# Seven-product (Winograd) matrix multiply for the PLE gate projection, with the FFN output kept in the Winograd operand layout

A Trainium2 kernel in Tile, reviewed for correctness before it was run.

## The reference

~~~python
import jax, jax.numpy as jnp
from jax import lax
import numpy as np
D_MODEL = 1024
BATCH = 1
SEQ = 512
DEPTH = 2
N_MIXERS = 2
MLA_HEADS = 8
MLA_Q_LORA = 256
MLA_KV_LORA = 256
MLA_NOPE = 128
MLA_ROPE = 64
MLA_V = 128
ROPE_THETA = 10000.0
Q_BLOCK = 128
HGRN_HEADS = 8
HGRN_DK = D_MODEL // HGRN_HEADS
HGRN_DV = D_MODEL // HGRN_HEADS
HGRN_CHUNK = 64
D_FF = ((8 * D_MODEL // 3 + 255) // 256) * 256
D_PLE = 256
LN_EPS = 1e-5
RMS_EPS = 1e-6
DEEPNORM_ALPHA = (2 * DEPTH) ** 0.25
DEEPNORM_BETA = (8 * DEPTH) ** -0.25
N_MLA_LAYERS = (DEPTH + N_MIXERS - 1) // N_MIXERS
N_HGRN_LAYERS = DEPTH // N_MIXERS
kernel_name = 'hybrid_mla_hgrn2_deepnorm_ple'
def layer_norm(x, g, b):
    xf = x.astype(jnp.float32)
    mu = jnp.mean(xf, axis=-1, keepdims=True)
    var = jnp.mean(jnp.square(xf - mu), axis=-1, keepdims=True)
    y = (xf - mu) * lax.rsqrt(var + LN_EPS) * g.astype(jnp.float32) + b.astype(jnp.float32)
    return y.astype(x.dtype)
def rms_norm(x, g):
    xf = x.astype(jnp.float32)
    y = xf * lax.rsqrt(jnp.mean(jnp.square(xf), axis=-1, keepdims=True) + RMS_EPS) * g.astype(jnp.float32)
    return y.astype(x.dtype)
def rope_tables(positions):
    inv_freq = ROPE_THETA ** (-jnp.arange(0, MLA_ROPE, 2, dtype=jnp.float32) / MLA_ROPE)
    ang = positions.astype(jnp.float32)[..., None] * inv_freq
    return jnp.cos(ang), jnp.sin(ang)
def apply_rope(t, cos, sin):
    half = t.shape[-1] // 2
    t1, t2 = t[..., :half], t[..., half:]
    out = jnp.concatenate([t1 * cos - t2 * sin, t2 * cos + t1 * sin], axis=-1)
    return out.astype(t.dtype)
def mla_mixer(x, cos, sin, w_dqkv, q_norm, kv_norm, w_uq, w_ukv, w_o):
    B, S, _ = x.shape
    H = MLA_HEADS
    down = x @ w_dqkv
    c_q = rms_norm(down[..., :MLA_Q_LORA], q_norm)
    c_kv = rms_norm(down[..., MLA_Q_LORA:MLA_Q_LORA + MLA_KV_LORA], kv_norm)
    k_rope = apply_rope(down[..., MLA_Q_LORA + MLA_KV_LORA:], cos, sin)
    q = (c_q @ w_uq).reshape(B, S, H, MLA_NOPE + MLA_ROPE)
    q_nope = q[..., :MLA_NOPE]
    q_rope = apply_rope(q[..., MLA_NOPE:], cos[:, :, None, :], sin[:, :, None, :])
    kv = (c_kv @ w_ukv).reshape(B, S, H, MLA_NOPE + MLA_V)
    k_nope, v = kv[..., :MLA_NOPE], kv[..., MLA_NOPE:]
    nblk = S // Q_BLOCK
    scale = (MLA_NOPE + MLA_ROPE) ** -0.5
    kpos = jnp.arange(S, dtype=jnp.int32)
    qpos = kpos.reshape(nblk, Q_BLOCK)
    def to_blocks(t):
        return jnp.moveaxis(t.reshape((B, nblk, Q_BLOCK) + t.shape[2:]), 1, 0)
    def attend(blk):
        qn, qr, qp = blk
        s = (jnp.einsum('bqhd,bkhd->bhqk', qn, k_nope)
             + jnp.einsum('bqhr,bkr->bhqk', qr, k_rope)).astype(jnp.float32) * scale
        s = jnp.where(kpos[None, None, None, :] <= qp[None, None, :, None], s, -jnp.inf)
        w = jax.nn.softmax(s, axis=-1).astype(v.dtype)
        return jnp.einsum('bhqk,bkhd->bqhd', w, v)
    o = lax.map(attend, (to_blocks(q_nope), to_blocks(q_rope), qpos))
    o = jnp.moveaxis(o, 0, 1).reshape(B, S, H * MLA_V)
    return o @ w_o
def hgrn2_mixer(x, lb, w_in, out_norm, w_o):
    B, S, _ = x.shape
    H, DK, DV, C = HGRN_HEADS, HGRN_DK, HGRN_DV, HGRN_CHUNK
    proj = x @ w_in
    q = jax.nn.silu(proj[..., :H * DK].astype(jnp.float32)).reshape(B, S, H, DK)
    f = proj[..., H * DK:2 * H * DK].astype(jnp.float32).reshape(B, S, H, DK)
    v = proj[..., 2 * H * DK:2 * H * DK + H * DV].astype(jnp.float32).reshape(B, S, H, DV)
    gate = proj[..., 2 * H * DK + H * DV:]
    lb = lb.reshape(H, DK)
    log_f = jnp.logaddexp(jnp.log(lb), jnp.log1p(-lb) + jax.nn.log_sigmoid(f))
    k = (1.0 - lb) * jax.nn.sigmoid(-f)
    n = S // C
    def to_chunks(t):
        return t.reshape(B, n, C, H, t.shape[-1]).transpose(1, 0, 3, 2, 4)
    causal = jnp.tril(jnp.ones((C, C), dtype=bool))
    def step(state, chunk):
        qc, kc, gc, vc = chunk
        G = jnp.cumsum(gc, axis=2)
        inter = jnp.einsum('bhtd,bhde->bhte', qc * jnp.exp(G), state)
        diff = G[:, :, :, None, :] - G[:, :, None, :, :]
        decay = jnp.exp(jnp.where(causal[:, :, None], diff, -jnp.inf))
        A = jnp.einsum('bhtd,bhsd,bhtsd->bhts', qc, kc, decay)
        intra = jnp.einsum('bhts,bhse->bhte', A, vc)
        G_last = G[:, :, -1:, :]
        new_state = (jnp.exp(G_last[:, :, 0, :])[..., None] * state
                     + jnp.einsum('bhsd,bhse->bhde', kc * jnp.exp(G_last - G), vc))
        return new_state, inter + intra
    s0 = jnp.zeros((B, H, DK, DV), jnp.float32)
    _, o = lax.scan(step, s0, (to_chunks(q), to_chunks(k), to_chunks(log_f), to_chunks(v)))
    o = o.transpose(1, 0, 3, 2, 4).reshape(B, S, H, DV)
    o = rms_norm(o, out_norm.reshape(H, DV))
    o = o * jax.nn.silu(gate.astype(jnp.float32)).reshape(B, S, H, DV)
    return o.reshape(B, S, H * DV).astype(x.dtype) @ w_o
def swiglu_ffn(x, w_in, w_down):
    h = x @ w_in
    g, u = h[..., :D_FF], h[..., D_FF:]
    return (jax.nn.silu(g) * u) @ w_down
def setup_inputs(seed: int = 0) -> dict:
    key = jax.random.key(seed)
    ks = jax.random.split(key, 24)
    def w(k, shape, fan_in, scale=1.0):
        return jax.random.normal(k, shape, jnp.float32) * (fan_in ** -0.5) * scale
    def gain(k, shape):
        return 1.0 + 0.05 * jax.random.normal(k, shape, jnp.float32)
    def bias(k, shape):
        return 0.02 * jax.random.normal(k, shape, jnp.float32)
    NM, NH = N_MLA_LAYERS, N_HGRN_LAYERS
    return {
        'x': jax.random.normal(ks[0], (BATCH, SEQ, D_MODEL), jnp.float32),
        'p': jax.random.normal(ks[1], (DEPTH, BATCH, SEQ, D_PLE), jnp.float32),
        'positions': jnp.tile(jnp.arange(SEQ, dtype=jnp.int32)[None, :], (BATCH, 1)),
        'mla_w_dqkv': w(ks[2], (NM, D_MODEL, MLA_Q_LORA + MLA_KV_LORA + MLA_ROPE), D_MODEL),
        'mla_q_norm': gain(ks[3], (NM, MLA_Q_LORA)),
        'mla_kv_norm': gain(ks[4], (NM, MLA_KV_LORA)),
        'mla_w_uq': w(ks[5], (NM, MLA_Q_LORA, MLA_HEADS * (MLA_NOPE + MLA_ROPE)), MLA_Q_LORA),
        'mla_w_ukv': w(ks[6], (NM, MLA_KV_LORA, MLA_HEADS * (MLA_NOPE + MLA_V)), MLA_KV_LORA),
        'mla_w_o': w(ks[7], (NM, MLA_HEADS * MLA_V, D_MODEL), MLA_HEADS * MLA_V, DEEPNORM_BETA),
        'hgrn_w_in': w(ks[8], (NH, D_MODEL, 2 * HGRN_HEADS * HGRN_DK + 2 * HGRN_HEADS * HGRN_DV), D_MODEL),
        'hgrn_lb_logits': 0.1 * jax.random.normal(ks[9], (DEPTH, HGRN_HEADS * HGRN_DK), jnp.float32),
        'hgrn_out_norm': gain(ks[10], (NH, HGRN_HEADS * HGRN_DV)),
        'hgrn_w_o': w(ks[11], (NH, HGRN_HEADS * HGRN_DV, D_MODEL), HGRN_HEADS * HGRN_DV, DEEPNORM_BETA),
        'ffn_w_in': w(ks[12], (DEPTH, D_MODEL, 2 * D_FF), D_MODEL),
        'ffn_w_down': w(ks[13], (DEPTH, D_FF, D_MODEL), D_FF, DEEPNORM_BETA),
        'ln_mix_g': gain(ks[14], (DEPTH, D_MODEL)),
        'ln_mix_b': bias(ks[15], (DEPTH, D_MODEL)),
        'ln_ffn_g': gain(ks[16], (DEPTH, D_MODEL)),
        'ln_ffn_b': bias(ks[17], (DEPTH, D_MODEL)),
        'ple_w_proj': w(ks[18], (DEPTH, D_PLE, D_MODEL), D_PLE),
        'ple_w_gate': w(ks[19], (DEPTH, D_MODEL, D_MODEL), D_MODEL),
    }
def reference(x, p, positions, mla_w_dqkv, mla_q_norm, mla_kv_norm, mla_w_uq, mla_w_ukv, mla_w_o,
              hgrn_w_in, hgrn_lb_logits, hgrn_out_norm, hgrn_w_o, ffn_w_in, ffn_w_down,
              ln_mix_g, ln_mix_b, ln_ffn_g, ln_ffn_b, ple_w_proj, ple_w_gate):
    cos, sin = rope_tables(positions)
    lb_soft = jax.nn.softmax(hgrn_lb_logits.astype(jnp.float32), axis=0)
    lower_bounds = jnp.cumsum(lb_soft, axis=0) - lb_soft[0:1]
    for i in range(DEPTH):
        j = i // N_MIXERS
        if i % N_MIXERS == 0:
            h = mla_mixer(x, cos, sin, mla_w_dqkv[j], mla_q_norm[j], mla_kv_norm[j],
                          mla_w_uq[j], mla_w_ukv[j], mla_w_o[j])
        else:
            h = hgrn2_mixer(x, lower_bounds[i], hgrn_w_in[j], hgrn_out_norm[j], hgrn_w_o[j])
        x = layer_norm(DEEPNORM_ALPHA * x + h, ln_mix_g[i], ln_mix_b[i])
        x = layer_norm(DEEPNORM_ALPHA * x + swiglu_ffn(x, ffn_w_in[i], ffn_w_down[i]), ln_ffn_g[i], ln_ffn_b[i])
        x = x + jax.nn.sigmoid(x @ ple_w_gate[i]) * (p[i] @ ple_w_proj[i])
    return x
_drawn_inputs = setup_inputs
def setup_inputs(seed=0):
    import zlib
    import numpy as np
    out = dict(_drawn_inputs(seed))
    spreads = {}
    factors = {'mla_q_norm': 8.0, 'mla_kv_norm': 8.0, 'hgrn_lb_logits': 8.0, 'hgrn_out_norm': 6.011}
    for name, (base, spread) in spreads.items():
        noise = np.random.default_rng([zlib.crc32(name.encode()), seed]).standard_normal(out[name].shape)
        drawn = base * np.exp(spread * noise) if base else spread * noise
        out[name] = __import__('jax').numpy.asarray(drawn.astype(out[name].dtype))
    for name, factor in factors.items():
        out[name] = (out[name] * factor).astype(out[name].dtype)
    return out
~~~

## The kernel before

This version passed the check below.

Parts that the change does not touch are left out, as marked.

~~~python
import math
from contextlib import ExitStack
import numpy as np
import concourse.bacc as bacc
import concourse.bass as bass
import concourse.tile as tile
from concourse import mybir
from concourse._compat import with_exitstack
from concourse.bass_utils import run_bass_kernel_spmd
from concourse.masks import make_identity
F32 = mybir.dt.float32
F32R = mybir.dt.float32r
BF16 = mybir.dt.bfloat16
I32 = mybir.dt.int32
U8 = mybir.dt.uint8
AF = mybir.ActivationFunctionType
ALU = mybir.AluOpType
AX = mybir.AxisListType
P = 128
S = 512
D = 1024
NT = S // P
KC = D // P
DEPTH = 2
H = 8
NOPE = 128
ROPE = 64
HALF = ROPE // 2
DFF = 2816
NF = DFF // P
LN_EPS = 1e-5
RMS_EPS = 1e-6
ALPHA = (2 * DEPTH) ** 0.25
SM_SCALE = (NOPE + ROPE) ** -0.5
NLEV = 7
NEG = -1e30
T2 = 4
MID_BUFS = {"ma": 5, "mb": 5}
SLOTS = 14
PSUM_BUFS = {"ps": 3, "sc": 2, "tp": 2, "wg": 1}
def _turn_words(e):
    from decimal import Decimal, getcontext
    getcontext().prec = 60
    pi = Decimal("3.14159265358979323846264338327950288419716939937510582097494")
    t = (Decimal(2) ** e) / (2 * pi)
    t -= t.to_integral_value(rounding="ROUND_HALF_EVEN")
    out = []
    for bits in (12, 24, 36):
        w = (t * 2 ** bits).to_integral_value(rounding="ROUND_HALF_EVEN") / Decimal(2) ** bits
        out.append(float(w))
        t -= w
    return out
def pair_view(u, v):
    assert u.ap == v.ap
    return bass.AP(u.tensor, u.offset, [u.ap[0], (v.offset - u.offset, 2), *u.ap[1:]])
class Rows:
    def __init__(self, b, dt=F32):
        self.z = [b.slot([P, 2, D], dt) for _ in range(NT // 2)]
    def __call__(self, t, cols=slice(None)):
        return self.z[t // 2][:, t % 2, cols]
class Pair:
    def __init__(self, b):
        self.b = b
        self.z = [[b.slot([P, 4, S], F32R) for _ in range(2)] for _ in range(KC // 4)]
    def __call__(self, kc, cols=slice(None)):
        return [z[:, kc % 4, cols] for z in self.z[kc // 4]]
    def sink(self, t, n, ps):
        hi, lo = (z[:, :, t * P:(t + 1) * P] for z in self.z[n])
        self.b.split(hi, lo, ps)
class Winograd:
    def __init__(self, b):
        self.b = b
        two = lambda: [b.slot([P, 2, 4, 256], F32R) for _ in range(2)]
        self.a1, self.s13, self.s24 = two(), two(), two()
        self.a2 = [b.slot([P, 2, 4, 256], F32R) for _ in range(2)]
        self.raw = [b.mid([P, 4, 256]) for _ in range(2)]
        self.at = {}
    def __call__(self, name):
        if name in ("A21", "A22"):
            z = self.a2[name == "A22"]
            return z[:, 0], z[:, 1]
        z, n = {"A11": (self.a1, 0), "A12": (self.a1, 1), "S1": (self.s13, 0), "S3": (self.s13, 1),
                "S2": (self.s24, 0), "S4": (self.s24, 1)}[name]
        return z[0][:, n], z[1][:, n]
    def sink(self, t, n, ps):
        b, nc = self.b, self.b.nc
        cs = slice(t % 2 * P, t % 2 * P + P)
        if t < 2:
            b.split(self.a1[0][:, n, :, cs], self.a1[1][:, n, :, cs], ps)
            nc.scalar.activation(self.raw[n][:, :, cs], ps, AF.Copy)
            return
        b.split(self.a2[n][:, 0, :, cs], self.a2[n][:, 1, :, cs], ps)
        if n == 0:
            a21 = b.small([P, 4, P], tag="t2", bufs=T2)
            nc.scalar.activation(a21, ps, AF.Copy)
            sx = b.mid([P, 2, 4, P], tag="mb")
            nc.vector.tensor_tensor(out=sx[:, 1], in0=self.raw[0][:, :, cs], in1=ps, op=ALU.subtract)
            self.at[t] = a21, sx
            return
        a21, sx = self.at.pop(t)
        sy = b.mid([P, 2, 4, P], tag="mb")
        nc.vector.tensor_tensor(out=sx[:, 0], in0=ps, in1=a21, op=ALU.add)
        nc.vector.tensor_tensor(out=sy[:, 0], in0=ps, in1=sx[:, 1], op=ALU.subtract)
        nc.vector.tensor_tensor(out=sy[:, 1], in0=self.raw[1][:, :, cs], in1=sy[:, 0], op=ALU.subtract)
        b.split(self.s13[0][:, :, :, cs], self.s13[1][:, :, :, cs], sx)
        b.split(self.s24[0][:, :, :, cs], self.s24[1][:, :, :, cs], sy)
class Builder:
    def __init__(self, ctx, tc, ins, out):
        self.tc, self.nc, self.i, self.out = tc, tc.nc, ins, out
        pool = lambda name, **kw: ctx.enter_context(tc.tile_pool(name=name, **kw))
        self.cst = pool("cst", bufs=1)
        self.big = pool("big", bufs=SLOTS)
        self.wp = pool("wp", bufs=5)
        self.t4 = pool("t4", bufs=4)
        self.sm = pool("sm", bufs=4)
        self.ps = pool("ps", bufs=4, space=bass.MemoryType.PSUM)
        self.n = 0
        self.pend = []
    def nm(self, s):
        self.n += 1
        return f"{s}_{self.n}"
    def bank(self, tag="ps"):
        return self.ps.tile([P, 512], F32, tag=tag, bufs=PSUM_BUFS[tag], name=self.nm(tag))
    def slot(self, shape, dt=F32):
        return self.big.tile(shape, dt, tag="big", bufs=SLOTS, name=self.nm("big"))
    def mid(self, shape, dt=F32, tag="ma"):
        return self.t4.tile(shape, dt, tag=tag, bufs=MID_BUFS[tag], name=self.nm(tag))
    def small(self, shape, dt=F32, tag="sm", bufs=4):
        return self.sm.tile(shape, dt, tag=tag, bufs=bufs, name=self.nm(tag))
    def split(self, hi, lo, src, eng=None):
        self.nc.scalar.activation(hi, src, AF.Copy)
        (eng or self.nc.vector).tensor_tensor(out=lo, in0=src, in1=hi.bitcast(F32), op=ALU.subtract)
    def split_dma(self, hi, lo, raw, src):
        self.nc.scalar.activation(hi, raw, AF.Copy)
        self.nc.scalar.activation(lo, hi.bitcast(F32), AF.Copy, scale=-1.0)
        self.nc.gpsimd.dma_start(lo, src, accum_op=ALU.add)
    def unit(self, src, pool=False):
        raw = self.wp.tile([P, 1024], F32, tag="raw", bufs=3, name=self.nm("raw"))
        self.nc.sync.dma_start(raw, src)
        hi = self.wp.tile([P, 1024], F32R, tag="whi", bufs=5, name=self.nm("whi"))
        lo = self.wp.tile([P, 1024], F32R, tag="wlo", bufs=5, name=self.nm("wlo"))
        self.split(hi, lo, raw, self.nc.gpsimd if pool else None)
        return hi, lo
    def mm3(self, ps, a, b, start, stop, more=False):
        mm = self.nc.tensor.matmul
        mm(ps, a[0], b[0], start=start, stop=False, skip_group_check=more)
        mm(ps, a[0], b[1], start=False, stop=False, skip_group_check=more)
        mm(ps, a[1], b[0], start=False, stop=stop, skip_group_check=more)
    def rstd(self, src, mul, eps, n):
        nc = self.nc
        v = self.small([P, n], tag="rv")
        nc.vector.tensor_scalar(out=v, in0=src, scalar1=mul, scalar2=eps, op0=ALU.mult, op1=ALU.add)
        r = self.small([P, n], tag="rr")
        nc.gpsimd.tensor_tensor(out=r, in0=v, in1=self.mhalf[:, :n], op=ALU.pow)
        return r
    def consts(self):
        nc, cst = self.nc, self.cst
        warm = self.small([P, 1], tag="warm", bufs=1)
        nc.vector.memset(warm, 0.0)
        nc.scalar.activation(warm, warm, AF.Sin)
        self.mhalf = cst.tile([P, 8], F32, name="mhalf")
        nc.vector.memset(self.mhalf, -0.5)
        self.ident = cst.tile([P, P], F32, name="ident")
        make_identity(nc, self.ident)
        self.identb = cst.tile([P, P], BF16, name="identb")
        nc.vector.tensor_copy(self.identb, self.ident)
        self.cmask = cst.tile([P, P], BF16, name="cmask")
        nc.vector.memset(self.cmask, 0.0)
        nc.gpsimd.affine_select(out=self.cmask, in_=self.cmask, pattern=[[-1, P]], compare_op=ALU.is_ge,
                                fill=NEG, base=0, channel_multiplier=1)
        self.cmask_r = cst.tile([P, P], BF16, name="cmask_r")
        nc.vector.memset(self.cmask_r, 0.0)
        nc.gpsimd.affine_select(out=self.cmask_r, in_=self.cmask_r, pattern=[[1, P]], compare_op=ALU.is_ge,
                                fill=NEG, base=0, channel_multiplier=-1)
        self.lmask = cst.tile([P, NLEV, 2, P // 2], U8, name="lmask")
        self.lb = cst.tile([P, H], F32, name="lb")
        self.oml = cst.tile([P, H], F32, name="oml")
    def load_small(self):
        nc = self.nc
        pos = self.small([P, NT], I32, tag="posi", bufs=1)
        nc.sync.dma_start(pos, self.i["positions"])
        invf = self.small([P, HALF], tag="invf", bufs=1)
        nc.sync.dma_start(invf, self.i["inv_freq"])
        lg = self.small([P, DEPTH, H], tag="lg", bufs=1)
        nc.sync.dma_start(lg, self.i["lb_logits"])
        self.rope_tables(pos, invf)
        self.lower_bounds(lg)
    def rope_tables(self, pos, invf):
        v = self.nc.vector
        W = [P, NT, HALF]
        cs = self.mid([P, 2, NT, HALF], tag="mb")
        self.cos, self.sin = cs[:, 0], cs[:, 1]
        tmp = self.mid([P, 5, NT, HALF])
        posf = self.small([P, NT], tag="posf", bufs=1)
        v.tensor_copy(posf, pos)
        rem, acc, pc, prod, frac = (tmp[:, k] for k in range(5))
        v.tensor_tensor(out=rem, in0=posf[:, :, None].broadcast_to(W), in1=invf[:, None, :].broadcast_to(W), op=ALU.mult)
        first = True
        for e in (20, 8, -4):
            magic = 1.5 * 2.0 ** (23 + e)
            v.tensor_scalar(out=pc, in0=rem, scalar1=magic, scalar2=magic, op0=ALU.add, op1=ALU.subtract)
            v.tensor_tensor(out=rem, in0=rem, in1=pc, op=ALU.subtract)
            c = [w * 2.0 ** -e for w in _turn_words(e)]
            v.tensor_scalar(out=prod, in0=pc, scalar1=c[0], scalar2=None, op0=ALU.mult)
            v.tensor_scalar(out=frac, in0=prod, scalar1=1.5 * 2.0 ** 23, scalar2=1.5 * 2.0 ** 23, op0=ALU.add, op1=ALU.subtract)
            v.tensor_tensor(out=prod, in0=prod, in1=frac, op=ALU.subtract)
            if first:
                v.tensor_copy(acc, prod)
            else:
                v.tensor_tensor(out=acc, in0=acc, in1=prod, op=ALU.add)
            first = False
            for w in c[1:]:
                v.scalar_tensor_tensor(out=acc, in0=pc, scalar=w, in1=acc, op0=ALU.mult, op1=ALU.add)
        v.scalar_tensor_tensor(out=acc, in0=rem, scalar=1.0 / (2 * math.pi), in1=acc, op0=ALU.mult, op1=ALU.add)
        lim = 0.49999997
        for dst, shift in ((self.cos, 0.25), (self.sin, 0.0)):
            v.tensor_scalar(out=prod, in0=acc, scalar1=shift, scalar2=None, op0=ALU.add)
            v.tensor_scalar(out=frac, in0=prod, scalar1=1.5 * 2.0 ** 23, scalar2=1.5 * 2.0 ** 23, op0=ALU.add, op1=ALU.subtract)
            v.tensor_tensor(out=prod, in0=prod, in1=frac, op=ALU.subtract)
            v.tensor_scalar(out=prod, in0=prod, scalar1=lim, scalar2=-lim, op0=ALU.min, op1=ALU.max)
            self.nc.scalar.activation(dst, prod, AF.Sin, scale=2 * math.pi)
    def lower_bounds(self, lg):
        v = self.nc.vector
        t = lambda tag: self.small([P, H], tag=tag, bufs=1)
        mx, e, s = t("lb_m"), self.small([P, DEPTH, H], tag="lb_e", bufs=1), t("lb_s")
        v.tensor_tensor(out=mx, in0=lg[:, 0], in1=lg[:, 1], op=ALU.max)
        v.tensor_tensor(out=e, in0=lg, in1=mx[:, None, :].broadcast_to([P, DEPTH, H]), op=ALU.subtract)
        self.nc.scalar.activation(e, e, AF.Exp)
        v.tensor_tensor(out=s, in0=e[:, 0], in1=e[:, 1], op=ALU.add)
        v.reciprocal(s, s)
        v.tensor_tensor(out=e, in0=e, in1=s[:, None, :].broadcast_to([P, DEPTH, H]), op=ALU.mult)
        v.tensor_tensor(out=s, in0=e[:, 0], in1=e[:, 1], op=ALU.add)
        v.tensor_tensor(out=self.lb, in0=s, in1=e[:, 0], op=ALU.subtract)
        v.tensor_scalar(out=self.oml, in0=self.lb, scalar1=-1.0, scalar2=1.0, op0=ALU.mult, op1=ALU.add)
    def to_feat(self, src, sink, t, n):
        ps = self.bank("tp")
        for c in range(4):
            self.nc.tensor.transpose(out=ps[:, c * P:(c + 1) * P], in_=src[:, c * P:(c + 1) * P], identity=self.ident)
        sink(t, n, ps.rearrange("p (c t) -> p c t", t=P))
    def defer(self, *args):
        self.pend.append(args)
    def flush(self):
        for args in self.pend:
            self.to_feat(*args)
        self.pend = []
    def ln_params(self, idx, slot=False):
        if slot:
            z = self.slot([P, 2, D])
        gb = (z[:, 0], z[:, 1]) if slot else (self.mid([P, D]), self.mid([P, D]))
        for n in range(2):
            self.nc.sync.dma_start(gb[n], self.i["ln"][2 * idx + n])
        return gb
    def ln_half(self, x, t, n, ps, st):
        xs = x(t, slice(n * 512, (n + 1) * 512))
        self.nc.vector.scalar_tensor_tensor(out=xs, in0=xs, scalar=ALPHA, in1=ps, op0=ALU.mult, op1=ALU.add,
                                            accum_out=st[:, n:n + 1])
    def ln_finish(self, x, t, st, gb, sink):
        nc, v = self.nc, self.nc.vector
        junk = self.small([P, D], BF16, tag="t2", bufs=T2)
        v.tensor_tensor(out=st[:, 2:3], in0=st[:, 0:1], in1=st[:, 1:2], op=ALU.add)
        v.tensor_scalar(out=st[:, 2:3], in0=st[:, 2:3], scalar1=-1.0 / D, scalar2=None, op0=ALU.mult)
        nc.scalar.activation(junk, x(t), AF.Square, bias=st[:, 2:3], accum_out=st[:, 3:4])
        r = self.rstd(st[:, 3:4], 1.0 / D, LN_EPS, 1)
        for n in range(2):
            sl = slice(n * 512, (n + 1) * 512)
            xs = x(t, sl)
            v.scalar_tensor_tensor(out=xs, in0=xs, scalar=st[:, 2:3], in1=gb[0][:, sl], op0=ALU.add, op1=ALU.mult)
        for n in range(2):
            sl = slice(n * 512, (n + 1) * 512)
            xs = x(t, sl)
            v.scalar_tensor_tensor(out=xs, in0=xs, scalar=r, in1=gb[1][:, sl], op0=ALU.mult, op1=ALU.add)
            self.defer(xs, sink, t, n)
    def new_stats(self):
        return self.small([P, 4], tag="lnst", bufs=6)
    def rows(self, lhs, units, consume, cut=()):
        for t in range(NT):
            n = 256 if t in cut else 512
            for c in range(0, 512, n):
                ps = self.bank()[:, :n]
                for u, w in enumerate(units):
                    for k in range(2):
                        kc = 2 * u + k
                        a = lhs(kc, slice(t * P, (t + 1) * P))
                        b = [z[:, k * 512 + c:k * 512 + c + n] for z in w]
                        self.mm3(ps, a, b, kc == 0, kc == KC - 1)
                self.flush()
                consume(t, slice(c, c + n), ps)
    def out_proj(self, lhs, src, x, ln):
        xT = Winograd(self)
        gb = self.ln_params(ln)
        st = [self.new_stats() for _ in range(NT)]
        self.rows(lhs, [self.unit(src[0, u]) for u in range(4)], lambda t, c, ps: self.ln_half(x, t, 0, ps, st[t]))
        def fin(t, c, ps):
            self.ln_half(x, t, 1, ps, st[t])
            self.ln_finish(x, t, st[t], gb, xT.sink)
        self.rows(lhs, [self.unit(src[1, u], u % 2 == 0) for u in range(4)], fin)
        return xT
    def gate_up(self, l, xT):
        nc, v = self.nc, self.nc.vector
        win = self.i["ffn_w_in"][l]
        hT = []
        N = 256
        def prep(j):
            ra, rb = (self.wp.tile([P, 1024], F32, tag="raw", bufs=3, name=self.nm("raw")) for _ in range(2))
            nc.sync.dma_start(ra, win[j, 0])
            nc.sync.dma_start(rb, win[j, 1])
            wt = lambda tag: self.wp.tile([P, 1024], F32R, tag=tag, bufs=5, name=self.nm(tag))
            h1, l1 = wt("whi"), wt("wlo")
            self.split_dma(h1, l1, ra, win[j, 0])
            ta, tb = self.mid([P, 1024]), self.mid([P, 1024])
            lo, up = slice(0, 512), slice(512, 1024)
            v.tensor_tensor(out=ta[:, up], in0=rb[:, up], in1=rb[:, lo], op=ALU.subtract)
            v.tensor_tensor(out=ta[:, lo], in0=rb[:, lo], in1=ra[:, lo], op=ALU.subtract)
            v.tensor_tensor(out=tb[:, lo], in0=ta[:, up], in1=ra[:, lo], op=ALU.add)
            v.tensor_tensor(out=tb[:, up], in0=tb[:, lo], in1=ra[:, up], op=ALU.subtract)
            b22 = self.mid([P, 2, 512], F32R)
            self.split_dma(b22[:, 0], b22[:, 1], rb[:, up], win[j, 1][:, up])
            h2, l2 = wt("whi"), wt("wlo")
            self.split(h2, l2, ta)
            h3, l3 = self.mid([P, 1024], F32R, "mb"), self.mid([P, 1024], F32R, "mb")
            self.split(h3, l3, tb)
            return {"B11": (h1[:, lo], l1[:, lo]), "B21": (h1[:, up], l1[:, up]), "B22": (b22[:, 0], b22[:, 1]),
                    "T1": (h2[:, lo], l2[:, lo]), "T3": (h2[:, up], l2[:, up]),
                    "T2": (h3[:, lo], l3[:, lo]), "T4": (h3[:, up], l3[:, up])}
        def product(ps, s, t, more=False):
            for kc in range(4):
                self.mm3(ps[:, :N], [z[:, kc * P:(kc + 1) * P] for z in t], [z[:, kc] for z in s],
                         kc == 0 and not more, kc == 3, more)
        def out(j):
            if j < 20 and j % 4 == 0:
                hT.append(self.slot([P, 4, S]))
            elif j == 20:
                hT.append(self.mid([P, 2, S]))
            return hT[j // 4][:, j % 4]
        def plain(h, w, half):
            ps = [self.bank(), self.bank()]
            for q in range(2):
                for kc in range(KC):
                    self.mm3(ps[q][:, :N], [z[:, kc * P:(kc + 1) * P] for z in w[q]],
                             [z[:, kc % 4] for z in xT(f"A{half + 1}{kc // 4 + 1}")], kc == 0, kc == KC - 1)
            g = self.small([P, N], tag="part", bufs=7)
            nc.scalar.activation(g, ps[0][:, :N], AF.Silu)
            v.tensor_tensor(out=h[:, half * N:(half + 1) * N], in0=ps[1][:, :N], in1=g, op=ALU.mult)
        def block(j):
            w = prep(j)
            h = out(j)
            part = lambda: self.small([P, N], tag="part", bufs=7)
            copy = lambda dst, src: nc.scalar.activation(dst, src[:, :N], AF.Copy)
            A, B = self.bank(), self.bank("sc")
            g0 = part()
            product(A, xT("A11"), w["B11"])
            copy(g0, A)
            product(B, xT("A12"), w["B21"])
            v.tensor_tensor(out=g0, in0=B[:, :N], in1=g0, op=ALU.add)
            nc.scalar.activation(g0, g0, AF.Silu)
            C = self.bank()
            u0, u1 = part(), part()
            product(C, xT("S1"), w["T1"])
            copy(u1, C)
            product(A, xT("S2"), w["T2"], True)
            copy(u0, A)
            d = self.bank("wg")
            product(d, xT("A22"), w["T4"])
            g1 = part()
            copy(g1, d)
            product(C, xT("S4"), w["B22"], True)
            v.tensor_tensor(out=u0, in0=C[:, :N], in1=u0, op=ALU.add)
            v.tensor_tensor(out=h[:, :N], in0=u0, in1=g0, op=ALU.mult)
            product(A, xT("S3"), w["T3"], True)
            v.tensor_tensor(out=g1, in0=A[:, :N], in1=g1, op=ALU.subtract)
            v.tensor_tensor(out=u1, in0=A[:, :N], in1=u1, op=ALU.add)
            nc.scalar.activation(g1, g1, AF.Silu)
            v.tensor_tensor(out=h[:, N:], in0=u1, in1=g1, op=ALU.mult)
        hs = [out(j) for j in range(2)]
        ws = [[self.unit(win[j, q], True) for q in range(2)] for j in range(2)]
        for half in range(2):
            for j in range(2):
                plain(hs[j], ws[j], half)
                self.flush()
        for j in range(2, NF):
            block(j)
        return hT
    def ffn(self, l, x, xT, ln):
        hT = self.gate_up(l, xT)
        gb = self.ln_params(ln, True)
        yT = Pair(self)
        acc = [(self.bank(f), self.bank(g)) for f, g in (("tp", "tp"), ("sc", "sc"), ("ps", "ps"), ("ps", "wg"))]
        NL = 3
        def hsplit(k):
            h = self.mid([P, 2, S], F32R)
            self.split(h[:, 0], h[:, 1], hT[k // 4][:, k % 4, :])
            return h[:, 0], h[:, 1]
        def part(k, t, h, w):
            for n in range(2):
                self.mm3(acc[t][n], [z[:, t * P:(t + 1) * P] for z in h],
                         [z[:, n * 512:(n + 1) * 512] for z in w], k == 0, k == NF - 1)
        for k in range(NF - NL):
            w, h = self.unit(self.i["ffn_w_down"][l, k]), hsplit(k)
            for t in range(NT):
                part(k, t, h, w)
        last = [(k, self.unit(self.i["ffn_w_down"][l, k]), hsplit(k)) for k in range(NF - NL, NF)]
        for t in range(NT):
            for k, w, h in last:
                part(k, t, h, w)
            self.flush()
            st = self.new_stats()
            for n in range(2):
                self.ln_half(x, t, n, acc[t][n], st)
            self.ln_finish(x, t, st, gb, yT.sink)
        return yT
    def ple(self, l, x, xT, last):
        nc = self.nc
        praw = self.mid([P, 2, S])
        nc.sync.dma_start(praw, self.i["p"][l])
        pT = (self.mid([P, 2, S], F32R), self.mid([P, 2, S], F32R))
        self.split(pT[0], pT[1], praw)
        pp = Rows(self)
        yT = None if last else Pair(self)
        for n in range(2):
            w = self.unit(self.i["ple_w_proj"][l, n])
            for t in range(NT):
                ps = self.bank()
                for k in range(2):
                    self.mm3(ps, [z[:, k, t * P:(t + 1) * P] for z in pT], [z[:, k * 512:(k + 1) * 512] for z in w], k == 0, k == 1)
                nc.scalar.activation(pp(t, slice(n * 512, (n + 1) * 512)), ps, AF.Copy)
        self.flush()
        for n in range(2):
            def fin(t, c, ps):
                sg = self.small([P, 512], tag="t2", bufs=T2)[:, c]
                c = slice(n * 512 + c.start, n * 512 + c.stop)
                nc.scalar.activation(sg, ps, AF.Sigmoid)
                xs = x(t, c)
                nc.vector.tensor_tensor(out=sg, in0=sg, in1=pp(t, c), op=ALU.mult)
                nc.vector.tensor_tensor(out=xs, in0=xs, in1=sg, op=ALU.add)
                if yT is None:
                    nc.sync.dma_start(self.out[:, t, c], xs)
                else:
                    self.defer(xs, yT.sink, t, n)
            self.rows(xT, [self.unit(self.i["ple_w_gate"][l, n, u]) for u in range(4)], fin, (NT - 1,) if last and n else ())
        return yT
    def rotate(self, dst, t1, t2, cos, sin, shape):
        v = self.nc.vector
        tmp = self.mid([P, 4, int(np.prod(shape[1:]))])
        a, b, c, d = (tmp[:, k] for k in range(4))
        r = lambda z: z.rearrange("p (a b) -> p a b", b=HALF)
        v.tensor_tensor(out=r(a), in0=t1, in1=cos, op=ALU.mult)
        v.tensor_tensor(out=r(b), in0=t2, in1=sin, op=ALU.mult)
        v.tensor_tensor(out=r(c), in0=t2, in1=cos, op=ALU.mult)
        v.tensor_tensor(out=r(d), in0=t1, in1=sin, op=ALU.mult)
        self.nc.gpsimd.tensor_tensor(out=dst[:, :, 0, 0:HALF], in0=r(a), in1=r(b), op=ALU.subtract)
        self.nc.gpsimd.tensor_tensor(out=dst[:, :, 0, HALF:ROPE], in0=r(c), in1=r(d), op=ALU.add)
        self.nc.scalar.activation(dst[:, :, 1, :], dst[:, :, 0, :], AF.Copy)
    def mla(self):
        nc = self.nc
        i = self.i
        gn = self.mid([P, 512])
        xr = [self.slot([P, 4, S]) for _ in range(2)]
        xT = Pair(self)
        dq = [(self.bank(f), self.bank(g)) for f, g in (("tp", "tp"), ("sc", "sc"), ("ps", "ps"), ("ps", "wg"))]
        def down(kc, t, w):
            for n in range(2):
                self.mm3(dq[t][n][:, :288], xT(kc, slice(t * P, (t + 1) * P)),
                         [z[:, n * 288:(n + 1) * 288] for z in w], kc == 0, kc == KC - 1)
        NL = 3
        ws = []
        for kc in range(KC):
            xk = xr[kc // 4][:, kc % 4]
            nc.sync.dma_start(xk, i["xT"][:, kc])
            raw = self.wp.tile([P, 576], F32, tag="raw", bufs=3, name=self.nm("raw"))
            nc.sync.dma_start(raw, i["mla_w_dqkv"][kc])
            self.split(*xT(kc), xk)
            w = [self.wp.tile([P, 576], F32R, tag=g, bufs=5, name=self.nm(g)) for g in ("whi", "wlo")]
            self.split(w[0], w[1], raw)
            ws.append(w)
            if kc < KC - NL:
                for t in range(NT):
                    down(kc, t, w)
            if kc == 2:
                self.load_small()
                nc.sync.dma_start(gn, i["mla_norm"])
        kr = self.mid([P, NT, ROPE])
        cT = [self.slot([P, 4, S], F32R) for _ in range(2)]
        csink = lambda t, n, ps: self.split(*(z[:, :, t * P:(t + 1) * P] for z in cT), ps)
        cns = []
        for t in range(NT):
            for kc in range(KC - NL, KC):
                down(kc, t, ws[kc])
            if t >= 2:
                self.to_feat(cns[t - 2], csink, t - 2, 0)
            ss = self.small([P, 2], tag="ss")
            junk = self.small([P, D], BF16, tag="t2", bufs=T2)
            for n in range(2):
                nc.scalar.activation(junk[:, :256], dq[t][n][:, :256], AF.Square, accum_out=ss[:, n:n + 1])
            r = self.rstd(ss, 1.0 / 256, RMS_EPS, 2)
            cn = self.small([P, 512], tag="t2", bufs=T2)
            for n in range(2):
                sl = slice(n * 256, (n + 1) * 256)
                nc.vector.scalar_tensor_tensor(out=cn[:, sl], in0=dq[t][n][:, :256], scalar=r[:, n:n + 1], in1=gn[:, sl],
                                               op0=ALU.mult, op1=ALU.mult)
                nc.vector.tensor_copy(kr[:, t, n * HALF:(n + 1) * HALF], dq[t][n][:, 256:288])
            cns.append(cn)
        cq = [z[:, 0:2] for z in cT]
        ckv = [z[:, 2:4] for z in cT]
        qs = [self.slot([P, 4, S], F32R) for _ in range(2)]
        vt = (Rows(self, F32R), Rows(self, F32R))
        wr = self.unit(i["mla_w_qr"])
        wv = [self.unit(i["mla_w_v"][n]) for n in range(2)]
        def rope_q(t):
            ps = self.bank()
            for k in range(2):
                self.mm3(ps, [z[:, k, t * P:(t + 1) * P] for z in cq], [z[:, k * 512:(k + 1) * 512] for z in wr], k == 0, k == 1)
            qd = self.mid([P, H, 2, ROPE])
            pv = ps.rearrange("p (h r) -> p h r", r=ROPE)
            cb_ = self.cos[:, t][:, None, :].broadcast_to([P, H, HALF])
            sb_ = self.sin[:, t][:, None, :].broadcast_to([P, H, HALF])
            self.rotate(qd, pv[:, :, :HALF], pv[:, :, HALF:], cb_, sb_, [P, H, HALF])
            return qd
        def rope_qT(t, qd):
            for g in range(2):
                qp = self.bank("tp")
                for h in range(4):
                    nc.tensor.transpose(out=qp[:, h * P:(h + 1) * P], in_=qd[:, 4 * g + h].rearrange("p a b -> p (a b)"), identity=self.ident)
                q3 = qp.rearrange("p (h t) -> p h t", t=P)
                dst = qs[g][:, :, t * P:(t + 1) * P]
                nc.scalar.activation(dst, q3, AF.Copy)
                nc.vector.tensor_tensor(out=dst[64:], in0=q3[64:], in1=dst[64:].bitcast(F32), op=ALU.subtract)
        def values(t):
            for n in range(2):
                ps = self.bank()
                for k in range(2):
                    self.mm3(ps, [z[:, k, t * P:(t + 1) * P] for z in ckv], [z[:, k * 512:(k + 1) * 512] for z in wv[n]], k == 0, k == 1)
                sl = slice(n * 512, (n + 1) * 512)
                self.split(vt[0](t, sl), vt[1](t, sl), ps)
        krd = self.mid([P, NT, 2, ROPE])
        kk = self.slot([P, 2, S], F32R)
        k1, k2 = kk[:, 0], kk[:, 1]
        qd = {}
        for t in range(NT):
# ... lines 539 to 544 left out
            if t:
                rope_qT(t - 1, qd[t - 1])
        kps = self.bank("tp")
        for t in range(NT):
            nc.tensor.transpose(out=kps[:, t * P:(t + 1) * P], in_=krd[:, t].rearrange("p a b -> p (a b)"), identity=self.ident)
        self.split(k1, k2, kps)
        oT = Pair(self)
        nope = {}
        wqk = {}
        def project(h, q):
            if h % 2 == 0 and q == 0:
                wqk[h // 2] = [z.rearrange("p (h q k f) -> p h q k f", h=2, q=2, k=2) for z in self.unit(i["mla_w_qk"][h // 2])]
            ps = self.bank()
            for k in range(2):
                self.mm3(ps, [z[:, h % 2, q, k] for z in wqk[h // 2]], [z[:, k] for z in (cq, ckv)[q]], k == 0, k == 1)
            tt = self.mid([P, 2, S], F32R)
            self.split(tt[:, 0], tt[:, 1], ps)
            nope[h, q] = (tt[:, 0], tt[:, 1])
        def softmax(h, t):
            nk = (t + 1) * P
            ts = slice(t * P, (t + 1) * P)
            ps = self.bank("sc")
            self.mm3(ps[:, :nk], [z[:, ts] for z in nope[h, 0]], [z[:, :nk] for z in nope[h, 1]], True, False)
            nc.tensor.matmul(ps[:, :nk], qs[h // 4][:, h % 4, ts], k1[:, :nk], start=False, stop=False)
            nc.tensor.matmul(ps[:, :nk], qs[h // 4][:, h % 4, ts], k2[:, :nk], start=False, stop=False)
            nc.tensor.matmul(ps[:, ts], self.identb, (self.cmask, self.cmask_r)[t % 2], start=False, stop=True)
            mx = self.small([P, 4], tag="mx")
            nc.vector.tensor_reduce(out=mx[:, 0:1], in_=ps[:, :nk], op=ALU.max, axis=AX.X)
            nc.vector.tensor_scalar(out=mx[:, 1:2], in0=mx[:, 0:1], scalar1=-SM_SCALE, scalar2=None, op0=ALU.mult)
            ex = self.small([P, 512], tag="t2", bufs=T2)
            nc.scalar.activation(ex[:, :nk], ps[:, :nk], AF.Exp, bias=mx[:, 1:2], scale=SM_SCALE, accum_out=mx[:, 2:3])
# ... lines 576 to 597 left out
        LAG = 3
# ... lines 599 to 615 left out
    def hgrn(self, xT):
# ... lines 617 to 625 left out
        for n in range(2):
            def fin(t, c, ps):
                a_.activation(vv(t, slice(n * 512, (n + 1) * 512)), ps, AF.Copy)
            self.rows(xT, [self.unit(i["hgrn_w_v"][n, u]) for u in range(4)], fin)
# ... lines 630 to 636 left out
        for p in range(H // 2):
            if p % 2 == 0:
                bt = [self.slot([P, 2, 2 * S]) for _ in range(2)]
                Q, K, A, F = (z[:, c] for z in bt for c in range(2))
            else:
                Q, K, A, F = (self.mid([P, 2 * S]) for _ in range(4))
# ... lines 643 to 672 left out
            for lev in range(NLEV):
                w = 1 << lev
                nb = S // w
                X = self.small([P, 512], tag="t2", bufs=T2)
# ... lines 677 to 695 left out
                F = Fn
# ... lines 697 to 729 left out
        for n in range(2):
            def fin(t, c, ps):
                sg = self.small([P, 512], tag="t2", bufs=T2)
                a_.activation(sg, ps, AF.Silu)
# ... lines 734 to 816 left out
def kernel(**inputs):
    nc = bacc.Bacc("TRN2", target_bir_lowering=False, num_devices=1, dynamic_dma_scratch_size=1024)
    arrays = layouts(**inputs)
    ins = {k: nc.dram_tensor(k, v.shape, mybir.dt.from_np(v.dtype), kind="ExternalInput").ap() for k, v in arrays.items()}
    out = nc.dram_tensor("out", (P, NT, D), F32, kind="ExternalOutput").ap()
# ... lines 822 to 827 left out
~~~

## The change

The PLE gate product `x @ ple_w_gate` moves from eight half-size block products to seven, reusing the Strassen–Winograd scheme already used for the FFN input projection. The FFN now emits its transposed output as a `Winograd` object, without the A21 block that only the plain path needs. A new `square` routine forms three of the four weight combinations in place, runs the seven products over six PSUM banks plus SBUF copies, and hands each 128×512 output piece to the gate epilogue. This trades TensorE time for some vector and scalar work.

~~~diff
--- before.py
+++ after.py
@@ -67,13 +67,14 @@
     def sink(self, t, n, ps):
         hi, lo = (z[:, :, t * P:(t + 1) * P] for z in self.z[n])
         self.b.split(hi, lo, ps)
 class Winograd:
-    def __init__(self, b):
+    def __init__(self, b, plain=True):
         self.b = b
+        self.plain = plain
         two = lambda: [b.slot([P, 2, 4, 256], F32R) for _ in range(2)]
         self.a1, self.s13, self.s24 = two(), two(), two()
-        self.a2 = [b.slot([P, 2, 4, 256], F32R) for _ in range(2)]
+        self.a2 = [b.slot([P, 2, 4, 256], F32R) if n or plain else None for n in range(2)]
         self.raw = [b.mid([P, 4, 256]) for _ in range(2)]
         self.at = {}
     def __call__(self, name):
         if name in ("A21", "A22"):
@@ -88,9 +89,10 @@
         if t < 2:
             b.split(self.a1[0][:, n, :, cs], self.a1[1][:, n, :, cs], ps)
             nc.scalar.activation(self.raw[n][:, :, cs], ps, AF.Copy)
             return
-        b.split(self.a2[n][:, 0, :, cs], self.a2[n][:, 1, :, cs], ps)
+        if n or self.plain:
+            b.split(self.a2[n][:, 0, :, cs], self.a2[n][:, 1, :, cs], ps)
         if n == 0:
             a21 = b.small([P, 4, P], tag="t2", bufs=T2)
             nc.scalar.activation(a21, ps, AF.Copy)
             sx = b.mid([P, 2, 4, P], tag="mb")
@@ -284,8 +286,78 @@
                         b = [z[:, k * 512 + c:k * 512 + c + n] for z in w]
                         self.mm3(ps, a, b, kc == 0, kc == KC - 1)
                 self.flush()
                 consume(t, slice(c, c + n), ps)
+    def square(self, xT, src, consume):
+        nc, v = self.nc, self.nc.vector
+        def load(i, j, tag):
+            z = []
+            for u in range(2):
+                r = self.mid([P, 1024], tag=tag) if tag != "raw" else self.wp.tile([P, 1024], F32, tag="raw", bufs=3, name=self.nm("raw"))
+                nc.sync.dma_start(r, src[j, 2 * i + u])
+                z.append(r)
+            return z
+        wt = lambda tag: self.wp.tile([P, 1024], F32R, tag=tag, bufs=5, name=self.nm(tag))
+        def given(z, i, j):
+            w = [(wt("whi"), wt("wlo")) for _ in range(2)]
+            for u in range(2):
+                self.split_dma(*w[u], z[u], src[j, 2 * i + u])
+            return w
+        def made(z):
+            w = [(wt("whi"), wt("wlo")) for _ in range(2)]
+            for u in range(2):
+                self.split(*w[u], z[u])
+            return w
+        def product(ps, s, w, more=False):
+            for t in range(2):
+                for kc in range(4):
+                    self.mm3(ps[t], [z[:, kc, t * P:(t + 1) * P] for z in s],
+                             [z[:, kc % 2 * 512:kc % 2 * 512 + 512] for z in w[kc // 2]],
+                             kc == 0 and not more, kc == 3, more)
+            self.flush()
+        def comb(out, a, b, op):
+            for u in range(2):
+                v.tensor_tensor(out=out[u], in0=a[u], in1=b[u], op=op)
+        def keep(ps, tag):
+            z = self.wp.tile([P, 2, 512], F32, tag="raw", bufs=3, name=self.nm("raw")) if tag == "raw" else \
+                self.mid([P, 2, 512], tag=tag)
+            for t in range(2):
+                nc.scalar.activation(z[:, t], ps[t], AF.Copy)
+            return z
+        A, B = [self.bank(), self.bank()], [self.bank("sc"), self.bank("sc")]
+        r11 = load(0, 0, "ma")
+        w = given(r11, 0, 0)
+        product(A, xT("A11"), w)
+        g0 = keep(A, "raw")
+        r21 = load(1, 0, "mb")
+        w = given(r21, 1, 0)
+        product(B, xT("A12"), w)
+        for t in range(2):
+            consume(t, 0, g0[:, t], B[t], ALU.add)
+        r12 = load(0, 1, "ma")
+        r22 = load(1, 1, "mb")
+        t1 = [self.wp.tile([P, 1024], F32, tag="raw", bufs=3, name=self.nm("raw")) for _ in range(2)]
+        comb(t1, r12, r11, ALU.subtract)
+        t3, t2, t4 = r12, r11, r21
+        comb(t3, r22, r12, ALU.subtract)
+        comb(t2, t3, r11, ALU.add)
+        comb(t4, t2, r21, ALU.subtract)
+        d = [self.bank("sc"), self.bank("sc")]
+        product(d, xT("A22"), made(t4))
+        g1 = keep(d, "mb")
+        C = [self.bank(), self.bank("wg")]
+        product(C, xT("S1"), made(t1))
+        u1 = keep(C, "ma")
+        product(A, xT("S2"), made(t2), True)
+        u0 = keep(A, "raw")
+        product(C, xT("S4"), given(r22, 1, 1), True)
+        for t in range(2):
+            consume(t, 1, u0[:, t], C[t], ALU.add)
+        w = made(t3)
+        product(A, xT("S3"), w, True)
+        for t in range(2):
+            consume(2 + t, 0, g1[:, t], A[t], ALU.subtract)
+            consume(2 + t, 1, u1[:, t], A[t], ALU.add)
     def out_proj(self, lhs, src, x, ln):
         xT = Winograd(self)
         gb = self.ln_params(ln)
         st = [self.new_stats() for _ in range(NT)]
@@ -382,9 +454,9 @@
         return hT
     def ffn(self, l, x, xT, ln):
         hT = self.gate_up(l, xT)
         gb = self.ln_params(ln, True)
-        yT = Pair(self)
+        yT = Winograd(self, False)
         acc = [(self.bank(f), self.bank(g)) for f, g in (("tp", "tp"), ("sc", "sc"), ("ps", "ps"), ("ps", "wg"))]
         NL = 3
         def hsplit(k):
             h = self.mid([P, 2, S], F32R)
@@ -423,21 +495,21 @@
                 for k in range(2):
                     self.mm3(ps, [z[:, k, t * P:(t + 1) * P] for z in pT], [z[:, k * 512:(k + 1) * 512] for z in w], k == 0, k == 1)
                 nc.scalar.activation(pp(t, slice(n * 512, (n + 1) * 512)), ps, AF.Copy)
         self.flush()
-        for n in range(2):
-            def fin(t, c, ps):
-                sg = self.small([P, 512], tag="t2", bufs=T2)[:, c]
-                c = slice(n * 512 + c.start, n * 512 + c.stop)
-                nc.scalar.activation(sg, ps, AF.Sigmoid)
-                xs = x(t, c)
-                nc.vector.tensor_tensor(out=sg, in0=sg, in1=pp(t, c), op=ALU.mult)
-                nc.vector.tensor_tensor(out=xs, in0=xs, in1=sg, op=ALU.add)
-                if yT is None:
-                    nc.sync.dma_start(self.out[:, t, c], xs)
-                else:
-                    self.defer(xs, yT.sink, t, n)
-            self.rows(xT, [self.unit(self.i["ple_w_gate"][l, n, u]) for u in range(4)], fin, (NT - 1,) if last and n else ())
+        def fin(t, n, s, ps, op):
+            c = slice(n * 512, (n + 1) * 512)
+            sg = self.small([P, 512], tag="t2", bufs=T2)
+            nc.vector.tensor_tensor(out=sg, in0=ps, in1=s, op=op)
+            nc.scalar.activation(sg, sg, AF.Sigmoid)
+            xs = x(t, c)
+            nc.vector.tensor_tensor(out=sg, in0=sg, in1=pp(t, c), op=ALU.mult)
+            nc.vector.tensor_tensor(out=xs, in0=xs, in1=sg, op=ALU.add)
+            if yT is None:
+                nc.sync.dma_start(self.out[:, t, c], xs)
+            else:
+                self.defer(xs, yT.sink, t, n)
+        self.square(xT, self.i["ple_w_gate"][l], fin)
         return yT
     def rotate(self, dst, t1, t2, cos, sin, shape):
         v = self.nc.vector
         tmp = self.mid([P, 4, int(np.prod(shape[1:]))])
~~~

## The check

The check is the build for the chip, then a run in the instruction-level simulator with its race detector on. The run must end, and the outputs must be finite and agree with the reference within bounds. The ways it can end:

A. it passes
B. a data race: two accesses to the same memory (SBUF, PSUM or DRAM) that nothing orders, a PSUM bank conflict among them
C. a semaphore race: a wait that different increments can meet, or an increment or clear that is not ordered with a wait and can change what the wait sees
D. deadlock or hang: instructions wait on each other for ever, whether the build finds the cycle, the simulator stops, or the run times out
E. NaN or inf turns up in an output or on the way
F. wrong values: finite, but they differ from the reference by more than the check allows
G. a read of memory that was never written or still holds another tile's data, or an access out of bounds
H. the build refuses the kernel: no space, an operand or instruction that the hardware rules do not allow, or a check of the builder such as low-precision accumulation
I. the chip stops the program with an error

## The review, before the run

**Algebra.** The sink gives S1 = A21+A22, S3 = A11−A21, S2 = A22−S3 and S4 = A12−S2.
- `square` gives T1 = B12−B11, T3 = B22−B12, T2 = T3+B11 and T4 = T2−B21.
- `g0`=P1, `g1`=A22·T4, `u1`=S1·T1, `u0`=P1+S2·T2, final C = S1·T1+S4·B22, and final A = P1+S2·T2+S3·T3.
- The outputs B+g0, C+u0, A−g1 and A+u1 are the four correct quadrants. `fin` computes `in0=ps, in1=s`, so the subtraction has the right sign.

**Indices.** `src[j, 2 * i + u]` matches the old `[l, n, u]`, with kc = 2u+k. `w[kc // 2]` and `kc % 2 * 512` pick the same columns. A21 is never requested, so the `None` entry is harmless.

**In-place weights.** `t3, t2, t4 = r12, r11, r21` overwrite loaded tiles. `given(r11)` and `given(r21)` read them earlier, and t1 is formed before r12 is overwritten. r22 stays intact for `given(r22, 1, 1)`. Tile orders these same-tile accesses.

**Big slots (14).**
- At the first sink, all hT reads (`hsplit`) are already behind in code order. x 2 + gb 1 + Winograd 7 = 10.
- `pp` brings this to 12 at most.
- In layer 0 the next `Pair` needs 4 more. x 2 + 7 + pp 2 + 4 = 15 would not fit all at once.
- z[0] is first written in the flush of `product(d, ...)`, after the last A11/A12 read. z[1] is first written in the flush of the S3 product, after a1, a2 and s24 are dead. It fits.

**"ma" (5), the tightest place.**
- In the FFN tail, three held `h` tiles plus `raw[0]` and `raw[1]` make 5. The hT remainder mid is dead after `hsplit(21)`.
- In `ple`, the raws live until sink(3,1), which the flush after the projection runs. raw 2 + praw 1 + pT 2 = 5.
- In `square`, r11 2 + r12 2 + `u1` 1 = 5. Each count reaches the limit without passing it, and no release waits on a later allocation.

**"mb" (5).** sx and sy take 2. r21 plus r22 take 4. `g1` comes after `made(t4)` has read r21, so even unreleased the total is 5.

**"raw" (3).** g0 1 + t1 2 = 3. `u0` follows `made(t1)`.

**whi/wlo (5).** Each product needs two, with two more ahead. "t2": a21, junk and sg stay within 4.

**PSUM (8 banks).** A takes 2 ps, C takes 1 ps and wg, B then d share 2 sc, and transposes take 2 tp. B is read by `consume` before d's first write. Reopening A and C with `start=False` after a stop and a copy is the sequence `gate_up` already uses with `skip_group_check`. Neither bank gets a foreign `first_mm`, so the written bits survive, as the Trainium skill's PSUM page requires. `fin` takes one PSUM input only.

**Deferred transposes.** After `square`, layer 0 leaves (2,0), (2,1), (3,0) and (3,1) pending, where previously only (3,1) was. `hgrn` first calls `rows`; its t=0 matmuls read token tile 0, whose two sinks ran inside `square`, and then it flushes before t=1. The hidden lines before `rows` could not have read the whole xT earlier either, because (3,1) was pending.

**x updates.** `fin` changes x in place only after the last FFN sink was flushed in `ple`, so the operand holds pre-gate values.

**Dtypes and space.** `split_dma` on [P,1024] F32R is the shape used in `gate_up`. No new tag and no larger tile appears, so the SBUF footprint is unchanged.

**Numerics.** S and T sums roughly double the operands, so rounding error grows by a small factor over the plain product. The FFN already tolerates this, and the gate error is damped by the sigmoid's slope of at most 0.25.

**Least trust.** The "ma" count across FFN tail, `ple` and `square`, three times exactly 5, and after that the unknown error margin.

A 86%, B 1%, C 1%, D 5%, E 0.5%, F 4%, G 1%, H 1%, I 0.5%

Forecast: A.

## The result

The version passed the check.

## An earlier try

An earlier version of this change read memory that it had not written, or went out of bounds:

~~~text
RuntimeError: Attempt to read data for sbuf tensor big_954_5882 (id: 728) accessed memory that's potentially conflicting with
  - big_713_4251 (line 127, id: 525)
~~~

From that version to this one:

~~~diff
--- before.py
+++ after.py
@@ -307,18 +307,19 @@
             for u in range(2):
                 self.split(*w[u], z[u])
             return w
         def product(ps, s, w, more=False):
             for t in range(2):
                 for kc in range(4):
                     self.mm3(ps[t], [z[:, kc, t * P:(t + 1) * P] for z in s],
                              [z[:, kc % 2 * 512:kc % 2 * 512 + 512] for z in w[kc // 2]],
                              kc == 0 and not more, kc == 3, more)
+            self.flush()
         def comb(out, a, b, op):
             for u in range(2):
                 v.tensor_tensor(out=out[u], in0=a[u], in1=b[u], op=op)
         def keep(ps, tag):
             z = self.wp.tile([P, 2, 512], F32, tag="raw", bufs=3, name=self.nm("raw")) if tag == "raw" else \
                 self.mid([P, 2, 512], tag=tag)
             for t in range(2):
                 nc.scalar.activation(z[:, t], ps[t], AF.Copy)
             return z
~~~

## Why

**Deferred transposes decide this version.** `fin` does not write `yT`. It calls `self.defer(xs, yT.sink, t, n)`, and the data reaches the `Pair` only when `flush` runs. In the old code `rows` flushed before each `consume`. `square` calls no `rows`, so it depends on the `self.flush()` at the end of `product`.

Counted over the seven calls in layer 0:
- The first two flushes find nothing, because `ple` has just flushed the FFN sinks.
- The third call (`A22`) writes (0,0) and (1,0).
- The fourth to sixth calls find nothing pending.
- The seventh (`S3`) writes (0,1) and (1,1).
- (2,0), (2,1), (3,0) and (3,1) stay pending after it.

`rows` in `hgrn` reads token tile 0 at t=0, then flushes, then reads tile 1. Everything it reads is therefore written first.

The earlier try lacked only that line and stopped with "Attempt to read data for sbuf tensor big_954_5882 … potentially conflicting with big_713_4251". Without it all eight sinks would still be pending when `hgrn` begins, so the t=0 reads of its first `rows` would come before the first write of the `Pair`. That the refused read is this one is inferred; the message names only tiles. That the one line cures it is shown by the pass.

**Big slots.** x 2, `Winograd` 7, `pp` 2 and `Pair` 4 make 15 against `SLOTS = 14`. They never coincide. `z[0]` is written in the third flush (13 even with `a1` counted), and `a1` has had its last read by then. `z[1]` comes in the seventh flush, when `a1`, `a2[1]` and `s24` are dead. Without the two `plain` tests, in `__init__` and in `sink`, the `Winograd` would fill one more slot for A21, which `square` never asks for.

**"ma", five buffers.** The FFN tail holds three `h` and two `raw` of the `Winograd`. `ple` holds those two, `praw` and two `pT`. `square` holds `r11`, `r12` (two each) and `u1`. Each makes five, and every earlier holder has its last read earlier in the code. A sixth would have had to wait for a release standing later; whether the scheduler could pull that forward was not run.

**PSUM.** `A` holds two "ps", `C` one "ps" and "wg", and `B` then `d` the two "sc". `B` is consumed before `d` is written. `A` and `C` grow by `product(..., True)`, so `start` is false. The PSUM page of the Trainium skill says that a later matmul without the first flag adds where the written bit is set. No other group starts in those banks. Omitting `True` on the S2 call would overwrite the first product and give wrong sums (not run).

**Weights combined in place.** `t3, t2, t4 = r12, r11, r21` reuses loaded tiles. `comb(t1, ...)` precedes `comb(t3, ...)`, and `given(r11, ...)` and `given(r21, ...)` precede the overwrites. With `comb(t3, ...)` first, T1 would be built from B22−B12 (not run).

**x updated in place.** The `self.flush()` in `ple` runs the FFN sinks of tile 3 before any `fin` changes x. The operand is therefore the value before the gate.

**Not settled.** How close the errors come to the bounds is not shown. Neither are the `hgrn` lines before its first `rows`.

## On a chip

The pass leaves open the accuracy on silicon and the speed gained from seven products instead of eight; no chip run or timing is shown. The Trainium skill's page on ScalarE activation tables says these functions are piecewise cubics with per-function error; apart from that, the sigmoid epilogue and the Winograd sums would still need comparing with the reference on a chip.

## The review in hindsight

The forecast was right, and its counts that are redone above hold. The deciding step was the "Deferred transposes" paragraph: it counted which sinks are still pending after `square` and checked that "its t=0 matmuls read token tile 0, whose two sinks ran inside `square`". The earlier try shows that this was the dangerous place.

Two weak points remain. "Least trust" went to the "ma" count, though the review's own numbers closed it at five. The `self.flush()` inside `product` is the line that gets token tile 0 of `yT` written before `rows` in `hgrn` reads it, and it deserved that rank.

The remark that lines before `rows` "could not have read the whole xT earlier either, because (3,1) was pending" covers only reads that include (3,1). Tiles (2,0), (2,1) and (3,0) are newly pending too, and a read of just those is not excluded by that argument.

## What to carry to other kernels

When a producer queues its writes for later, list for every new path where the queue is emptied and compare that with the first read of each part. Replacing a loop that flushed as a side effect removes that flush, and the earlier try failed until one was put back. With a slot given at first write, count the live tiles at each first write rather than at each creation; here 15 tiles pass through 14 slots because they are never all live.
